# A change to a kernel

A Trainium2 kernel in Tile. Each change is traced through the code before it is run; then its result is given, and at the end why.

## The inputs

From the reference program:

~~~python
D_MODEL = 1024
BATCH = 1
SEQ = 512
DEPTH = 2
N_EVEN = (DEPTH + 1) // 2
N_ODD = DEPTH // 2
HEAD_DIM = 64
ATT_HEADS = D_MODEL // (2 * HEAD_DIM)
ATT_WIDTH = ATT_HEADS * HEAD_DIM
ROPE_DIM = HEAD_DIM // 4
ROPE_THETA = 500000.0
DILATED_BRANCHES = ((128, 1), (512, 4), (2048, 16))
ATT_BLOCK = 128
NEG_INF = -1e30
SSM_WIDTH = D_MODEL - ATT_WIDTH
SSM_GROUP = 16
SSM_GROUPS = SSM_WIDTH // SSM_GROUP
SSM_STATE = 64
EVEN_IN = 3 * ATT_WIDTH + SSM_WIDTH
LRU_WIDTH = D_MODEL
LRU_BLOCKS = 4
LRU_BLOCK_DIM = LRU_WIDTH // LRU_BLOCKS
CONV_WIDTH = 4
RG_C = 8.0
FFN_HIDDEN = -(-8 * D_MODEL // (3 * 256)) * 256
NORM_EPS = 1e-6
kernel_name = 'hybrid_dilated_attn_s5_rglru_block'
~~~

The reference program's inputs, by name, type and shape:

~~~text
x: float32 [1, 512, 1024]
positions: int32 [1, 512]
norm_mix_pre: float32 [2, 1024]
norm_mix_post: float32 [2, 1024]
norm_ffn_pre: float32 [2, 1024]
norm_ffn_post: float32 [2, 1024]
ev_w_in: float32 [1, 1024, 2048]
ev_w_out: float32 [1, 1024, 1024]
s5_a_re: float32 [1, 32, 64]
s5_a_im: float32 [1, 32, 64]
s5_log_dt: float32 [1, 32]
s5_b_re: float32 [1, 32, 64, 16]
s5_b_im: float32 [1, 32, 64, 16]
s5_c_re: float32 [1, 32, 16, 64]
s5_c_im: float32 [1, 32, 16, 64]
s5_d: float32 [1, 32, 16]
s5_w_glu: float32 [1, 512, 512]
od_w_in: float32 [1, 1024, 2048]
od_w_out: float32 [1, 1024, 1024]
rg_conv_w: float32 [1, 4, 1024]
rg_conv_b: float32 [1, 1024]
rg_w_r: float32 [1, 4, 256, 256]
rg_b_r: float32 [1, 1024]
rg_w_i: float32 [1, 4, 256, 256]
rg_b_i: float32 [1, 1024]
rg_lam: float32 [1, 1024]
ffn_w_gate: float32 [2, 1024, 2816]
ffn_w_up: float32 [2, 1024, 2816]
ffn_w_down: float32 [2, 2816, 1024]
~~~

## The kernel

This version passes the check below. Parts that the changes do not touch are left out, as marked.

~~~python
import heapq
import math
from contextlib import ExitStack
import numpy as np
import concourse.bass as bass
import concourse.tile as tile
from concourse import mybir
from concourse._compat import with_exitstack
F32 = mybir.dt.float32
F32R = mybir.dt.float32r
I32 = mybir.dt.int32
AF = mybir.ActivationFunctionType
ALU = mybir.AluOpType
PSUM = bass.MemoryType.PSUM
DRAM = bass.MemoryType.DRAM
P = 128
S = 512
D = 1024
NF = D // P
NT = S // P
HID = 2816
NH = HID // P
HEADS = 8
HD = 64
RH = 8
EPS = 1e-6
SG = 32
SP = 64
CH = 16
TC = 8
NK = S // TC
MAGIC = 12582912.0
S5_FIRST = 18000.0
S5_STEP = 7800.0
EV_TAIL = 4
EXTRA = 10
NORM_CS = (1400.0, 3000.0)
NORM_BC = (1500.0, 3000.0)
NORM_F = 1000.0
NDVE = 1
AT_D = 2
GLU_G = 10
GLU_P = 13
TURN = 9000.0
# ... lines 45 to 48 left out
def _split_const(v, bits):
    m, e = math.frexp(v)
    return math.ldexp(math.floor(math.ldexp(m, bits)), e - bits)
TWO_PI = 2.0 * math.pi
# ... lines 53 to 55 left out
PI_F = float(np.nextafter(np.float32(math.pi), np.float32(0)))
C_ID = 0
C_PERM = C_ID + P
C_BIAS = C_PERM + P
C_JR = C_BIAS + 512
C_FREQ = C_JR + 9
C_EYE16 = C_FREQ + RH
C_N = C_EYE16 + CH
# ... lines 64 to 79 left out
def hybrid_trunk(
    ctx: ExitStack,
    tc: tile.TileContext,
    x, positions, norm_mix_pre, norm_mix_post, norm_ffn_pre, norm_ffn_post,
# ... lines 84 to 87 left out
):
    nc = tc.nc
    dve, act, pool = nc.vector, nc.scalar, nc.gpsimd
    sb = ctx.enter_context(tc.tile_pool(name="sb", bufs=1))
    psum = ctx.enter_context(tc.tile_pool(name="psum", bufs=1, space=PSUM))
    dr = ctx.enter_context(tc.tile_pool(name="dr", bufs=1, space=DRAM))
    def dump(name, ap):
        if dbg is not None and name in dbg:
            nc.sync.dma_start(dbg[name], ap)
    sets = {}
    def share(**kw):
        for k, v in kw.items():
            sets[k] = list(v)
    def bank(name, use="main"):
        q = sets[use]
        q.append(q.pop(0))
        return psum.tile([P, 512], F32, tag=f"bank{q[-1]}", name=name)
    def side(name):
        return bank(name, "side")
# ... lines 107 to 110 left out
    def start(gen, delay=0.0):
        heapq.heappush(steps, (clock[0] + delay, seq[0], gen))
        seq[0] += 1
    def step_one():
        due, _, gen = heapq.heappop(steps)
        clock[0] = max(clock[0], due)
        try:
            start(gen, next(gen))
        except StopIteration:
            pass
    def tick():
        while steps and steps[0][0] <= clock[0]:
            step_one()
    def drain():
        while steps:
            step_one()
    in_order = [False]
    pe_order = [False]
    ready = set()
    def seq_of(ins):
        if in_order[0]:
            tc.keep_in_program_order(ins)
    class Products:
        def matmul(self, o, lhsT, rhs, start, stop):
            self.pin(nc.tensor.matmul(o, lhsT=lhsT, rhs=rhs, start=start, stop=stop))
            n = 1
            for s in rhs.shape[1:]:
                n *= s
            clock[0] += max(n, 128) * 4 / 2.4 if rhs.dtype == F32 else n / 2.4
        def pin(self, ins):
            if in_order[0] or pe_order[0]:
                tc.keep_in_program_order(ins)
        def transpose(self, o, i, ident):
            self.pin(nc.tensor.transpose(o, i, ident))
            clock[0] += P * 2 / 2.4
    pe = Products()
    HT = S // 2
    HS = [slice(0, HT), slice(HT, S)]
    places = [(sb, f"w{i}") for i in range(22)]
    retired = set()
    def place(nm, dtype, base=None):
        p = next(p for p in places if base is None or p[0] is base)
        places.remove(p)
        return p[0].tile([P, S], dtype, tag=p[1], name=nm), p
    def give(ps):
        places.extend(p for p in ps if p not in retired)
    def shaped(t, n):
        return t.rearrange("p (k n) -> p k n", n=n)
    class Raw:
        def __init__(self, nk, n, nm, src=None, base=None):
            self.n, self.step = n, S // n
            self.parts, self.places = [], []
            for i in range(0, nk, self.step):
                t, p = place(f"wraw_{nm}_{i}", F32, base)
                self.parts.append(shaped(t, n))
                self.places.append(p)
                if src is not None:
                    nc.sync.dma_start(self.parts[-1], src[:, i:i + self.step])
        def free(self):
            give(self.places)
    class Chunk:
        def __init__(self, raw, nm, alloc=None, view=None, base=None):
            n, self.step = raw.n, raw.step
            self.places, self.parts = [], []
            for i, src in enumerate(raw.parts):
                pair = []
                for q in ("hi", "lo"):
                    if alloc is not None:
                        t = alloc(f"w{q}_{nm}_{i}")
                    else:
                        t, p = place(f"w{q}_{nm}_{i}", F32R, base)
                        self.places.append(p)
# ... lines 183 to 185 left out
                if view is None:
                    act.activation(hi, src, AF.Copy)
                    dve.tensor_tensor(lo, src, hi.bitcast(F32), op=ALU.subtract)
                else:
                    for j in range(self.step):
                        r = src[:, j].rearrange("p (q g c) -> p q g c", g=8, c=CH)
                        act.activation(view(hi[:, j]), r, AF.Copy)
                        dve.tensor_tensor(view(lo[:, j]), r, view(hi[:, j]).bitcast(F32), op=ALU.subtract)
                give(raw.places[i:i + 1])
        def __call__(self, k):
            hi, lo = self.parts[k // self.step]
            return hi[:, k % self.step], lo[:, k % self.step]
        def free(self):
            give(self.places)
    def wchunk(src, nk, n, nm, **kw):
        return Chunk(Raw(nk, n, nm, src), nm, **kw)
    def wcols(w, c0, nk, nm, **kw):
        return wchunk(w[:, c0:c0 + P].rearrange("(k p) n -> p k n", p=P), nk, P, nm, **kw)
    def wrows(w, k0, nk, c0, nm, **kw):
        return wchunk(w[k0 * P:(k0 + nk) * P, c0:c0 + 512].rearrange("(k p) n -> p k n", p=P), nk, 512, nm, **kw)
    def wrows_cg(w, k0, nk, c0, nm, **kw):
        raw = Raw(nk, 512, nm)
        for k in range(nk):
            nc.sync.dma_start(raw.parts[k][:, 0], w[(k0 + k) * P:(k0 + k + 1) * P, c0:c0 + 512].rearrange(
                "(g c) n -> c g n", c=CH))
        return Chunk(raw, nm, **kw)
    def mm3(o, a, bhi, blo, first, last):
        ahi, alo = a
        pe.matmul(o, lhsT=ahi, rhs=bhi, start=first, stop=False)
        pe.matmul(o, lhsT=ahi, rhs=blo, start=False, stop=False)
        pe.matmul(o, lhsT=alo, rhs=bhi, start=False, stop=last)
        tick()
    cst = sb.tile([P, C_N], F32, name="cst")
    nc.sync.dma_start(cst[:, 0:P], consts[:, 0:P])
    tab_cm = tc.tile_pool(name="s5tab", bufs=1)
    tabp = tab_cm.__enter__()
    first_cm = tc.tile_pool(name="first", bufs=1)
    fp = first_cm.__enter__()
    xtok = [fp.tile([P, D], F32, name=f"xtok{t}") for t in range(NT)]
    vecs = [fp.tile([SP, P], F32, name=f"vec{i}") for i in range(2)]
    def load_x(t):
        nc.sync.dma_start(xtok[t], x[0, t * P:(t + 1) * P, :])
    vcol = {}
    def load_vecs(i, lst):
        row = 0
        for nm, ap in lst:
            f = ap.flatten_outer_dims() if len(ap.shape) > 2 else ap
            n = int(np.prod(ap.shape)) // P
            nc.sync.dma_start(vecs[i][row:row + n, :], f.rearrange("a (b c) -> (a b) c", c=P))
            vcol[nm] = i * SP + row
            row += n
        assert row == SP
    def s5_loads():
        rows = fp.tile([SG, 4, SP], F32, name="s5rows")
# ... lines 240 to 242 left out
        drow = fp.tile([SG, CH], F32, name="s5drow")
        nc.sync.dma_start(drow, s5_d[0])
        dt = fp.tile([P, SG], F32, name="s5dt0")
        nc.sync.dma_start(dt, s5_log_dt.partition_broadcast(P))
        cc = [fp.tile([P, 4, 2, SP], F32, name=f"s5cc{i}") for i in range(2)]
# ... lines 248 to 261 left out
    posi = sb.tile([NT, P], I32, name="posi")
# ... lines 263 to 265 left out
    ones = sb.tile([P, P], F32, name="ones")
    dve.memset(ones, 1.0)
    neghalf = sb.tile([P, NT], F32, name="neghalf")
    dve.memset(neghalf, -0.5)
    halfpi = sb.tile([P, 1], F32, name="halfpi")
    dve.memset(halfpi, math.pi / 2)
    sgn = sb.tile([P, 1], F32, name="sgn")
    dve.memset(sgn[0:SP], 1.0)
    dve.memset(sgn[SP:P], -1.0)
    cols = sb.tile([P, P], F32, name="cols")
    def turn_vecs(i):
        b = side(f"vps{i}")
        pe.transpose(b[:, 0:SP], vecs[i], ident[0:SP, 0:SP])
        dve.tensor_copy(cols[:, i * SP:(i + 1) * SP], b[:, 0:SP])
    def col(nm, i):
        r = vcol[nm] + i
        return cols[:, r:r + 1]
    turn_vecs(0)
    def rstd_of(ssum, n, nm, mark=lambda ins: None):
        t = sb.tile([P, n], F32, tag="rs_t", bufs=2, name=f"rst_{nm}")
        y = sb.tile([P, n], F32, tag="rs_y", bufs=2, name=f"rsy_{nm}")
        mark(dve.tensor_scalar(t, ssum, 1.0 / D, EPS, op0=ALU.mult, op1=ALU.add))
        mark(pool.tensor_tensor(y, t, neghalf[:, 0:n], op=ALU.pow))
        return y
    def col_sums(srcs, t0, n, nm, use="side"):
        b = bank(f"cs_{nm}", use)
        for t in range(n):
            ss = srcs(t0 + t)
            for i, s in enumerate(ss):
                pe.matmul(b[:, t:t + 1], lhsT=s, rhs=ones[:, 0:1], start=(i == 0), stop=(i == len(ss) - 1))
        return b[:, 0:n]
    def bcast_row(r, n, nm, use="side"):
        b = bank(f"bc_{nm}", use)
        for t in range(n):
            pe.matmul(b[:, t * P:(t + 1) * P], lhsT=r[:, t:t + 1].to_broadcast([P, P]), rhs=ident, start=True, stop=True)
        return b[:, 0:n * P]
    def bcast_sb(r, nm, use="side"):
        b = bcast_row(r, NT, nm, use)
        o = sb.tile([P, S], F32, tag="bcast", bufs=1, name=f"bcs_{nm}")
        act.activation(o, b, AF.Copy)
        return o
    xT = [sb.tile([P, S], F32, tag="xT", bufs=NF, name=f"xT_{f}") for f in range(NF)]
    def xg_tiles(nm):
        return ([sb.tile([P, S], F32R, tag="xh", bufs=NF, name=f"xh_{nm}{f}") for f in range(NF)],
                [sb.tile([P, S], F32R, tag="xl", bufs=NF, name=f"xl_{nm}{f}") for f in range(NF)])
    def pre_rstd(nm):
        accs = []
        for f in (0, 4, 1, 5, 2, 6, 3, 7):
            eng = dve if f < NF // 2 else pool
            if f % (NF // 2) == 0:
                accs.append(sb.tile([P, S], F32, tag="sqacc", bufs=2, name=f"sqacc_{nm}{f}"))
                act.activation(accs[-1], xT[f], AF.Square)
            else:
                q = sb.tile([P, S], F32, tag="sq", bufs=2, name=f"sq_{nm}{f}")
# ... lines 320 to 323 left out
    def out_proj(wget, ks, yh, yl, pname, layer, nm, otile, gname, glayer, ntail, tail_alloc, early):
        n = len(ks)
        o = []
        acc = sb.tile([P, S], F32, tag="sqacc", bufs=2, name=f"oacc_{nm}")
# ... lines 328 to 336 left out
        for i in range(4):
# ... lines 338 to 341 left out
            else:
                q = sb.tile([P, S], F32, tag="sq", bufs=2, name=f"osq_{nm}{i}")
# ... lines 344 to 365 left out
            def srcs(t):
                return [acc[:, t * P:(t + 1) * P], acc2[h][:, t % 2 * P:(t % 2 + 1) * P]]
# ... lines 368 to 373 left out
            def split_lo():
                f = late.pop(0)
                seq_of(dve.scalar_tensor_tensor(xl[f][:, HS[h]], xT[f][:, HS[h]], col(gname, glayer * NF + f),
                                                xh[f][:, HS[h]].bitcast(F32), op0=ALU.mult, op1=ALU.subtract))
# ... lines 378 to 394 left out
        for h in range(2):
            for i in range(4):
# ... lines 397 to 402 left out
                q = sb.tile([P, HT], F32, tag="sqh", bufs=2, name=f"oqs_{nm}{h}{i}")
# ... lines 404 to 415 left out
    def rows_of(w):
        return lambda k, c0, nm, **kw: wrows(w, k, 2, c0, nm, **kw)
    def x_split(src, h, l, g):
        act.activation(h, src, AF.Copy, scale=g)
        dve.scalar_tensor_tensor(l, src, g, h.bitcast(F32), op0=ALU.mult, op1=ALU.subtract)
    NFIRST = 4
    def first_cols(lst, nm):
        return [wcols(w, c0, NF, f"{nm}{i}", base=sb) for i, (w, c0) in enumerate(lst[:NFIRST])]
# ... lines 424 to 452 left out
    def run(gen, mid):
        next(gen)
        mid()
        for _ in gen:
            pass
    def ffn_cols(layer):
        return [(w[layer], n * P) for n in range(NH) for w in (ffn_w_gate, ffn_w_up)]
    def ffn_up(layer, xh, xl, first, nm, hp):
# ... lines 461 to 463 left out
        HK = NF // 2
        def mid():
            env["rb"] = bcast_sb(pre_rstd(nm), nm, "mid")
        def gated(gt, ut, n):
            dve.tensor_tensor(gt, gt, env["rb"], op=ALU.mult)
            act.activation(gt, gt, AF.Silu)
            pool.tensor_tensor(ut, ut, env["rb"], op=ALU.mult)
            h = hp.tile([P, S], F32, tag=f"hh{n}", name=f"hh_{nm}{n}")
            pool.tensor_tensor(h, ut, gt, op=ALU.mult)
            hidden.append(h)
        def out_tiles(n):
            return (sb.tile([P, S], F32, tag="gt", bufs=2, name=f"gt_{nm}{n}"),
                    sb.tile([P, S], F32, tag="ut", bufs=2, name=f"ut_{nm}{n}"))
        def evac(i, b):
            n = i // 2
            if i % 2 == 0:
                env[n] = out_tiles(n)
                dve.tensor_copy(env[n][0], b)
            else:
                act.activation(env[n][1], b, AF.Copy)
        heads = gemm_cols(cols2[:NFIRST], first, xh, xl, nm, evac)
        next(heads)
        def pair_weights(n, alloc=None, base=None):
            r0, r1 = [Raw(NF, P, f"{nm}{n}{i}", cols2[2 * n + i][0][:, n * P:(n + 1) * P].rearrange(
                "(k p) n -> p k n", p=P), base=base) for i in range(2)]
            (a11, a12), (a21, a22) = r0.parts, r1.parts
            rs = Raw(NF, P, f"s_{nm}{n}", base=base)
            rt = Raw(HK, P, f"t_{nm}{n}")
            (s1, s4), (s2,) = rs.parts, rt.parts
            pool.tensor_tensor(s1, a21, a22, op=ALU.add)
            pool.tensor_tensor(s2, s1, a11, op=ALU.subtract)
            pool.tensor_tensor(a21, a11, a21, op=ALU.subtract)
            pool.tensor_tensor(s4, a12, s2, op=ALU.subtract)
            return [Chunk(t, f"{nm}{n}{q}", alloc=alloc) for t, q in ((r0, "a"), (rs, "c"), (r1, "d"), (rt, "b"))]
# ... lines 498 to 500 left out
        wa, wc, wd, wb = pair_weights(
            NFIRST // 2, lambda name: hp.tile([P, S], F32R, tag=f"hh{next(own)}", name=name), sb)
        t1 = [(xh[k][:, HS[1]], xl[k][:, HS[1]]) for k in range(HK)]
        th, tl = [], []
        for k in range(HK):
            a = hp.tile([P, S], F32, tag=f"hh{7 + k % 2}", name=f"xa_{nm}{k}")
            b = hp.tile([P, S], F32, tag=f"hh{9 + k % 2}", name=f"xb_{nm}{k}")
# ... lines 508 to 515 left out
            h = hp.tile([P, 3, HT], F32R, tag="tq", bufs=8, name=f"th_{nm}{k}")
            l = hp.tile([P, 3, HT], F32R, tag="tq", bufs=8, name=f"tl_{nm}{k}")
# ... lines 518 to 526 left out
        X = {
# ... lines 528 to 534 left out
        def product(o, w2, k0, x):
            for k in range(HK):
                mm3(o, w2(k0 + k), x[k][0], x[k][1], k == 0, k == HK - 1)
        for n in range(NFIRST // 2, NH):
# ... lines 539 to 559 left out
            e = sb.tile([P, S], F32, tag="sq", bufs=2, name=f"pu_{nm}{n}")
            e2 = sb.tile([P, S], F32, tag="sqacc", bufs=2, name=f"pv_{nm}{n}")
# ... lines 562 to 572 left out
        for n in range(NH):
            if n < 4:
                h, _ = place(f"hi_{nm}{n}", F32R, hp)
            elif n < 16:
                h = sb.tile([P, S], F32R, tag="xh" if n < 12 else "xl", bufs=NF, name=f"hi_{nm}{n}")
            else:
                h = hp.tile([P, 3, HT], F32R, tag="tq", bufs=8, name=f"hi_{nm}{n}")
# ... lines 580 to 583 left out
            else:
                l = hp.tile([P, S], F32R, tag=f"hh{n - 1}", name=f"lo_{nm}{n}")
# ... lines 586 to 589 left out
    def spare(i, name):
        return sb.tile([P, S], F32, tag="gt" if i < 2 else "ut", bufs=2, name=name)
    def ffn(layer, xh, xl, first):
        with tc.tile_pool(name=f"hid{layer}", bufs=1) as hp:
# ... lines 594 to 596 left out
            def otile(i, name):
                if i < 4:
                    return spare(i, name)
                return hp.tile([P, S], F32, tag=f"hh{i - 1}", name=name)
            free = iter([21, 0, 1, 2, *range(7, 15)])
            def alloc(name):
                return hp.tile([P, S], F32R, tag=f"hh{next(free)}", name=name)
# ... lines 604 to 607 left out
    def ffn_last(xh, xl, first):
        hp = ctx.enter_context(tc.tile_pool(name="hid1", bufs=1))
# ... lines 610 to 625 left out
        def mm(t, h, k, w2):
            hi, lo = w2(h)
            tt = slice(t * P, t * P + P)
            o = banks[t][h]
            pe.matmul(o, lhsT=hh[k][:, tt], rhs=hi, start=(k == 0), stop=False)
            pe.matmul(o, lhsT=hh[k][:, tt], rhs=lo, start=False, stop=False)
            pe.matmul(o, lhsT=hl[k][:, tt], rhs=hi, start=False, stop=(k == NH - 1))
        def wdown(k):
            return wchunk(ffn_w_down[1][k * P:(k + 1) * P, :].rearrange("p (h n) -> p h n", n=S), 2, S, f"fo{k}")
# ... lines 635 to 642 left out
        for t in range(NT):
            ss = sb.tile([P, 2], F32, tag="ss", bufs=2, name=f"ss{t}")
            ys = []
            for h in range(2):
                for j in range(ntail):
                    mm(t, h, NH - ntail + j, tw[j])
                q = sb.tile([P, S], F32, tag="sq", bufs=2, name=f"fsq{t}{h}")
                act.activation(q, banks[t][h], AF.Square, accum_out=ss[:, h:h + 1])
                y = sb.tile([P, S], F32, tag="gt" if h else "ut", bufs=2, name=f"yo{t}{h}")
                dve.tensor_tensor(y, banks[t][h], grow[h], op=ALU.mult)
                ys.append(y)
            s1 = sb.tile([P, 1], F32, tag="s1", bufs=2, name=f"s1{t}")
# ... lines 655 to 659 left out
    def wrap(pl, a, n, nm, eng=None):
        eng = eng or dve
        k = pl.tile([P, n], F32, tag=f"wr{n}{'' if eng is dve else 'p'}", bufs=1, name=f"wr_{nm}")
# ... lines 663 to 667 left out
        else:
            t = pl.tile([P, n], F32, tag=f"wt{n}", bufs=1, name=f"wt_{nm}")
# ... lines 670 to 673 left out
    def sincos(pl, a, n, nm, sscale=1.0):
        s = pl.tile([P, n], F32, name=f"sin_{nm}")
        c = pl.tile([P, n], F32, name=f"cos_{nm}")
        act.activation(s, a, AF.Sin, scale=sscale)
        dve.scalar_tensor_tensor(a, a, -1.0, a, op0=ALU.mult, op1=ALU.max)
        act.activation(c, a, AF.Sin, scale=-1.0, bias=halfpi)
        return s, c
    def exp_exact(pl, a, n, nm):
        t = pl.tile([P, n], F32, name=f"ex_t_{nm}")
        k = pl.tile([P, n], F32, name=f"ex_k_{nm}")
        e = pl.tile([P, n], F32, name=f"ex_e_{nm}")
# ... lines 685 to 696 left out
    GP = 4
    def s5_turn(lp):
# ... lines 699 to 702 left out
        d2 = fp.tile([SG, CH, 2], F32, name="s5drow2")
# ... lines 704 to 707 left out
        d = lp.tile([P, SG // GP], F32, name="s5d")
        dve.tensor_copy(d, b[:, 64:72])
        ar = fp.tile([P, SG], F32, name="s5ar")
        dve.tensor_copy(ar, b[:, 0:SG])
        ai = fp.tile([P, SG], F32, name="s5ai")
        dve.tensor_copy(ai, b[:, SG:2 * SG])
        s5_raw.update(ar=ar, ai=ai)
        T = {"d": d}
        bt = [lp.tile([P, SG, CH], F32, tag=f"s5b{i}", name=f"s5b{i}") for i in range(2)]
# ... lines 717 to 720 left out
        cT = [lp.tile([P, SG, CH], F32, name=f"s5cT{i}") for i in range(2)]
# ... lines 722 to 728 left out
    def s5_params(lp, T):
        with tc.tile_pool(name="s5t", bufs=1) as tp:
            ar, ai, dt = s5_raw["ar"], s5_raw["ai"], s5_raw["dt"]
            edt, _, _ = exp_exact(tp, dt, SG, "dt")
            lam = tp.tile([P, SG], F32, name="s5lam")
            dve.tensor_tensor(lam, ar, edt, op=ALU.mult)
            th = tp.tile([P, SG], F32, name="s5th")
# ... lines 736 to 738 left out
            def outer(o, c, r, n, eng=None):
                (eng or dve).tensor_tensor(o.rearrange("p (g j) -> p g j", j=n), c.unsqueeze(2).to_broadcast([P, SG, n]),
                                  r.unsqueeze(1).to_broadcast([P, SG, n]), op=ALU.mult)
            la = tp.tile([P, SG * 9], F32, name="s5la")
            outer(la, lam, jr, 9)
            mag, mp, ms = exp_exact(tp, la, SG * 9, "mag")
            ph = tp.tile([P, SG * 9], F32, name="s5ph")
            outer(ph, th, jr, 9)
            wrap(tp, ph, SG * 9, "ph")
            ph8 = tp.tile([P, SG], F32, name="s5ph8")
            pool.tensor_scalar(ph8, th, 8.0, None, op0=ALU.mult)
            wrap(tp, ph8, SG, "ph8", pool)
            for nm, src in (("b", ph8), ("a", None)):
                pk = tp.tile([P, SG * 9], F32, name=f"s5pk{nm}")
# ... lines 753 to 756 left out
                ph64 = tp.tile([P, SG], F32, tag="s5ph64", name=f"s5ph64{nm}")
# ... lines 758 to 762 left out
            sh = tp.tile([P, SG], F32, name="s5sh")
# ... lines 764 to 766 left out
            r8 = lp.tile([P, SG], F32, name="s5r8")
            dve.tensor_copy(r8, m3[:, :, 8])
            T["r8"] = r8
            em = tp.tile([P, SG], F32, name="s5em")
            s1 = ms.rearrange("p (g j) -> p g j", j=9)[:, :, 1]
            p1 = mp.rearrange("p (g j) -> p g j", j=9)[:, :, 1]
            nr = tp.tile([P, SG], F32, name="s5nr")
# ... lines 774 to 782 left out
            den = tp.tile([P, SG], F32, name="s5den")
            den2 = tp.tile([P, SG], F32, name="s5den2")
# ... lines 785 to 788 left out
            qr = tp.tile([P, SG], F32, name="s5qr")
            qi = tp.tile([P, SG], F32, name="s5qi")
            qt = tp.tile([P, SG], F32, name="s5qt")
# ... lines 792 to 800 left out
            a1 = lp.tile([P, SG, 9], F32, name="s5a1")
            a2 = lp.tile([P, SG, 9], F32, name="s5a2")
# ... lines 803 to 806 left out
            mr = tp.tile([P, SG, TC], F32, name="s5mr")
            mi = tp.tile([P, SG, TC], F32, name="s5mi")
            mt = tp.tile([P, SG, TC], F32, name="s5mt")
# ... lines 810 to 818 left out
            m1 = lp.tile([P, SG, TC], F32, name="s5m1")
            m2 = lp.tile([P, SG, TC], F32, name="s5m2")
# ... lines 821 to 827 left out
    def s5_tables(lp, T, pc):
        gs = slice(pc * GP, pc * GP + GP)
        gm = lp.tile([P, GP, 9, CH], F32, tag="s5gm", bufs=3, name=f"s5gm{pc}")
        tm = lp.tile([P, GP, 9, CH], F32, tag="s5tm", name=f"s5tm{pc}")
        def cb(i):
            return T["c"][i][:, gs].unsqueeze(2).to_broadcast([P, GP, 9, CH])
        def ab(n):
            return T[n][:, gs].unsqueeze(3).to_broadcast([P, GP, 9, CH])
        em = lp.tile([P, GP, CH, TC], F32, tag="s5em", bufs=3, name=f"s5em{pc}")
        tn = lp.tile([P, GP, CH, TC], F32, tag="s5tn", name=f"s5tn{pc}")
        def bb(i):
            return T["b"][i][:, gs].unsqueeze(3).to_broadcast([P, GP, CH, TC])
        def mb(n):
            return T[n][:, gs].unsqueeze(2).to_broadcast([P, GP, CH, TC])
# ... lines 842 to 847 left out
        cs = lp.tile([P, GP, 8, 8], F32, tag="s5cs", bufs=2, name=f"s5cs{pc}")
        sn = lp.tile([P, GP, 8, 8], F32, tag="s5sn", bufs=2, name=f"s5sn{pc}")
        t2 = lp.tile([P, GP, 8, 8], F32, tag="s5x4", name=f"s5t4{pc}")
        def ka(n):
            return T[n][:, gs, 0:8].unsqueeze(3).to_broadcast([P, GP, 8, 8])
        def kb(n):
            return T[n][:, gs, 0:8].unsqueeze(2).to_broadcast([P, GP, 8, 8])
# ... lines 855 to 857 left out
        t3 = lp.tile([P, GP, 8, 8], F32, tag="s5x4", name=f"s5t3{pc}")
# ... lines 859 to 861 left out
        r8 = lp.tile([P, GP, NK], F32, tag="s5r8", bufs=2, name=f"s5r8{pc}")
# ... lines 863 to 865 left out
    def s5_piece(lp, T, pc, ud, st):
        q, g0 = pc // 2, pc % 2 * GP
        if g0 == 0:
            u = lp.tile([P, 8, NK], F32, tag="s5u", bufs=3, name=f"s5u{q}")
            nc.sync.dma_start(u, ud.rearrange("(g c) (i k) -> (c i) g k", c=CH, i=TC))
            st["u", q] = u
            st["ys", q] = lp.tile([P, 8, NK], F32, tag="s5ys", bufs=2, name=f"s5ys{q}")
        u, ys = st["u", q], st["ys", q]
        em, gm, r8, cs, sn = s5_tables(lp, T, pc)
        yield S5_E
        bw = lp.tile([P, GP, P], F32, tag="s5bw", bufs=1, name=f"s5bw{pc}")
# ... lines 877 to 887 left out
        ws = lp.tile([P, 2, W4], F32, tag="s5x1", bufs=2, name=f"s5ws{pc}")
        act.activation(ws.rearrange("p h n -> p (h n)"), b, AF.Copy)
        t = lp.tile([P, 2, W4], F32, tag="s5x2", bufs=1, name=f"s5t{pc}")
        dve.tensor_tensor(t, sn.unsqueeze(1).to_broadcast([P, 2, W4]), ws[:, ::-1, :], op=ALU.mult)
        dve.tensor_tensor(ws, cs.unsqueeze(1).to_broadcast([P, 2, W4]), ws, op=ALU.mult)
        dve.tensor_tensor(ws[:, 0], ws[:, 0], t[:, 0], op=ALU.add)
        dve.tensor_tensor(ws[:, 1], ws[:, 1], t[:, 1], op=ALU.subtract)
        gs = lp.tile([P, 2, W4], F32, tag="s5x1", bufs=2, name=f"s5g{pc}")
        for h in range(2):
            dve.tensor_tensor_scan(gs[:, h], r8, ws[:, h], 0.0, op0=ALU.mult, op1=ALU.add)
        yield S5_Z
        zs = lp.tile([P, 15, CH], F32, tag="s5zs", name=f"s5zs{pc}")
        pool.memset(zs[:, 0:7], 0.0)
        b = bank(f"s5zps{pc}", "s5z")
        for g in range(GP):
            pe.matmul(b[32 * g:32 * g + 32, 0:P], lhsT=em[:, g].rearrange("p c i -> p (c i)")[:, 0:P:4],
                      rhs=gm[:, g, 0:TC, :].rearrange("p j c -> p (j c)"), start=True, stop=True)
        act.activation(zs[:, 7:].rearrange("p j c -> p (j c)"), b[:, 0:P], AF.Copy)
        dve.scalar_tensor_tensor(zs[:, 7], cst[:, C_EYE16:C_EYE16 + CH], T["d"][:, pc:pc + 1], zs[:, 7],
                                 op0=ALU.mult, op1=ALU.add)
        st["zps"] += 1
        tt = lp.tile([P, GP, P], F32, tag="s5tt", bufs=2, name=f"s5tt{pc}")
        for g in range(GP):
            z1 = zs[32 * g:32 * g + 32:2].rearrange("e l c -> e (l c)")[:, 0:P]
            nc.sync.dma_start(tt[:, g, :], bass.AP(z1.tensor, z1.offset, [list(z1.ap)[0], [CH, TC], [1, P]]))
        t = lp.tile([P, 2, W4], F32, tag="s5x2", bufs=1, name=f"s5t2{pc}")[:, 0]
        dve.tensor_tensor(t, sn, gs[:, 1], op=ALU.mult)
        dve.tensor_tensor(gs[:, 0], cs, gs[:, 0], op=ALU.mult)
        xs = lp.tile([P, GP, NK], F32, tag="s5xs", bufs=1, name=f"s5xs{pc}")
        dve.memset(xs[:, :, 0:1], 0.0)
        g3 = gs[:, 0].rearrange("p (g k) -> p g k", g=GP)
        t3 = t.rearrange("p (g k) -> p g k", g=GP)
        dve.tensor_tensor(xs[:, :, 1:NK], g3[:, :, 0:NK - 1], t3[:, :, 0:NK - 1], op=ALU.subtract)
        yield S5_Y
        yb = bank(f"s5y{pc}", "s5y")
# ... lines 923 to 928 left out
        if g0:
            yd = dr.tile([P, S], F32, name=f"yd{q}")
            nc.sync.dma_start(yd, ys.rearrange("p g k -> p (g k)"))
            y = sb.tile([P, S], F32, tag="sq" if q < 2 else "sqacc", bufs=2, name=f"s5yf{q}")
            nc.sync.dma_start(y.rearrange("p (j k) -> p j k", j=TC),
                              yd.rearrange("(j c) (g k) -> (c g) j k", c=CH, g=8))
            st["yf", q] = y
    def even_layer():
        w = ev_w_in[0]
        xh, xl = xg_tiles("m0")
        ub = [bank(f"ub{i}") for i in range(4)]
        for h in range(2):
# ... lines 941 to 957 left out
            if h == 0:
                T = s5_turn(tabp)
                turn_vecs(1)
        ssum = sb.tile([P, NT], F32, name="ssum0")
        sx = sb.tile([P, NT], F32, name="sx0")
        for t in range(NT):
            for h, s in enumerate((ssum, sx)):
                j = sb.tile([P, S], F32, tag="sq", bufs=2, name=f"xsq{t}{h}")
                act.activation(j, xtok[t][:, h * 512:(h + 1) * 512], AF.Square, accum_out=s[:, t:t + 1])
        dve.tensor_tensor(ssum, ssum, sx, op=ALU.add)
        r1 = rstd_of(ssum, NT, "m0")
        rq = sb.tile([P, NT], F32, name="rq")
        dve.tensor_scalar(rq, r1, -0.125, None, op0=ALU.mult)
        r = sb.tile([P, NT], F32, name="r0")
# ... lines 972 to 974 left out
        for q in range(4):
            up = sb.tile([P, TC, NK], F32, tag="gt" if q < 2 else "ut", bufs=2, name=f"up{q}")
            dve.tensor_tensor(up.rearrange("p i k -> p k i")[:, :, ::-1], ub[q].rearrange("p (k i) -> p k i", i=TC),
                              rb.rearrange("p (k i) -> p k i", i=TC), op=ALU.mult)
            ud = dr.tile([P, S], F32, name=f"ud{q}")
            nc.sync.dma_start(ud, up.rearrange("p i k -> p (i k)"))
# ... lines 981 to 984 left out
        with tc.tile_pool(name="even", bufs=1) as lp:
# ... lines 986 to 988 left out
    def even_body(w, xh, xl, r, rq, uds, T, lp):
        share(qkv=(4, 0, 1, 2, 3), s5z=(5,), s5w=(6,), s5y=(7,), turn=(2,))
        posf = sb.tile([P, HT], F32, tag="sqh", bufs=2, name="posf")[0:NT, 0:P]
# ... lines 992 to 994 left out
        posc = lp.tile([P, NT], F32, name="posc")
        dve.tensor_copy(posc, b[:, 0:NT])
        ang = lp.tile([P, NT * RH], F32, name="ang")
# ... lines 998 to 1000 left out
        rsn, rcs = sincos(lp, ang, NT * RH, "rope")
        st = {"zps": 0}
        for pc in range(8):
            start(s5_piece(lp, T, pc, uds[pc // 2], st), S5_FIRST + S5_STEP * pc)
        def qkv_gemm(s, at_k=lambda k: None):
            banks = [bank(f"qkv{s}{t}", "qkv") for t in range(NT)]
# ... lines 1007 to 1020 left out
            for t in range(NT):
                of = lp.tile([P, S], F32, tag="av", bufs=4, name=f"v{t}") if s == 2 else spare(t, f"qk{s}{t}")
                o = of.rearrange("p (h d) -> p h d", d=HD)
                act.activation(of, banks[t], AF.Copy, scale=(rq if s == 0 else r)[:, t:t + 1])
                ts.append(o)
                if s < 2:
# ... lines 1027 to 1029 left out
                    tm = [lp.tile([P, HEADS, RH], F32, tag=f"rp{i}", bufs=1, name=f"rp{i}_{s}{t}") for i in range(4)]
# ... lines 1031 to 1033 left out
                    dve.tensor_tensor(tm[3], t1, sbb, op=ALU.mult)
                    dve.tensor_tensor(t1, tm[0], tm[1], op=ALU.subtract)
                    dve.tensor_tensor(t2, tm[2], tm[3], op=ALU.add)
            return ts
        def turned(ts, s, out):
            yield TURN
            for hp in range(4):
                b = bank(f"tr{s}{hp}", "turn")
                for t in range(NT):
                    pe.transpose(b[:, t * P:(t + 1) * P],
                                 ts[t][:, 2 * hp:2 * hp + 2, :].rearrange("p h d -> p (h d)"), ident)
                o = lp.tile([P, S], F32, tag="qkT", bufs=8, name=f"qkT{s}{hp}")
                act.activation(o, b, AF.Copy)
                out.append(o)
                yield 700.0
        yh, yl = [], []
        late = {}
        def attention(qb, hp, ls, obs):
            nk = (qb + 1) * P
            svs = []
            for e in range(2):
                hs = slice(e * HD, e * HD + HD)
                sp = bank(f"asc{qb}{hp}{e}", "score")
                pe.matmul(sp[:, 0:nk], lhsT=qT[hp][hs, qb * P:(qb + 1) * P], rhs=kT[hp][hs, 0:nk],
                          start=True, stop=True)
                sv = sb.tile([P, S], F32, tag="xh", bufs=NF, name=f"asv{qb}{hp}{e}")
                mn = lp.tile([P, 1], F32, tag="amn", bufs=4, name=f"amn{qb}{hp}{e}")
                dve.tensor_tensor_reduce(sv[:, 0:nk], sp[:, 0:nk], cst[:, C_BIAS + 512 - nk:C_BIAS + 512], 1.0, 3e38,
                                         ALU.add, ALU.min, accum_out=mn)
                with tc.issue_after(late["gelu"]) if "gelu" in late else ExitStack():
                    late["exp"] = act.activation(sv[:, 0:nk], sv[:, 0:nk], AF.Exp, scale=-1.0, bias=mn,
                                                 accum_out=ls[:, 2 * hp + e:2 * hp + e + 1]).ins
                svs.append(sv)
            yield 1
            pts = []
            for e in range(2):
                pb = bank(f"apt{qb}{hp}{e}", "turn")
                for kb in range(qb + 1):
                    pe.transpose(pb[:, kb * P:(kb + 1) * P], svs[e][:, kb * P:(kb + 1) * P], ident)
                pt = sb.tile([P, S], F32, tag="xl", bufs=NF, name=f"apT{qb}{hp}{e}")
                if e:
                    act.activation(pt[:, 0:nk], pb[:, 0:nk], AF.Copy)
                else:
                    dve.tensor_copy(pt[:, 0:nk], pb[:, 0:nk])
                pts.append(pt)
            yield 2
            ob = obs[qb]
            for kb in range(qb + 1):
                for e in range(2):
                    pe.matmul(ob[e * HD:e * HD + HD, hp * P:(hp + 1) * P], lhsT=vt[kb][:, 2 * hp + e, :],
                              rhs=pts[e][:, kb * P:(kb + 1) * P], start=(kb == 0), stop=(kb == qb))
            if hp < 3:
                return
            rl = lp.tile([P, HEADS], F32, tag="arl", bufs=2, name=f"arl{qb}")
            dve.reciprocal(rl, ls)
            rb = bank(f"arb{qb}", "turn")
            for f in range(4):
                for e in range(2):
                    pe.matmul(rb[e * HD:e * HD + HD, f * P:(f + 1) * P],
                              lhsT=rl[:, 2 * f + e:2 * f + e + 1].to_broadcast([P, HD]), rhs=ident, start=True, stop=True)
            rs = sb.tile([P, S], F32, tag="xh", bufs=NF, name=f"ars{qb}")
            act.activation(rs, rb, AF.Copy)
            of = sb.tile([P, S], F32, tag="xh", bufs=NF, name=f"aot{qb}")
            dve.tensor_tensor(of, ob, rs, op=ALU.mult)
            qs = slice(qb * P, (qb + 1) * P)
            for f in range(4):
                o = of[:, f * P:(f + 1) * P]
                act.activation(yh[f][:, qs], o, AF.Copy)
                dve.tensor_tensor(yl[f][:, qs], o, yh[f][:, qs].bitcast(F32), op=ALU.subtract)
        qT, kT = [], []
        start(turned(qkv_gemm(0), 0, qT))
# ... lines 1105 to 1112 left out
        def scores(i):
            qb, hp = units[i]
            if qb not in lss:
                lss[qb] = lp.tile([P, HEADS], F32, tag="als", bufs=2, name=f"als{qb}")
            live[i] = attention(qb, hp, lss[qb], obs)
            next(live[i])
        def at_k(k):
            if k >= NF - AT_D:
                if k == NF - AT_D:
                    while len(kT) < 4 or st["zps"] < 8:
                        step_one()
                    share(score=(1, 5))
                scores(k - NF + AT_D)
        vt = qkv_gemm(2, at_k)
        share(turn=(0, 4), att=(2,), glu=(3, 6, 7, 0))
        for f in range(4):
            yh.append(sb.tile([P, S], F32R, tag="xl", bufs=NF, name=f"yh{f}"))
            yl.append(sb.tile([P, S], F32R, tag="gt" if f < 2 else "ut", bufs=2, name=f"yl{f}"))
        gb, yf = [], []
        def glu():
            gw = [wrows_cg(s5_w_glu[0], k0, 2, 0, f"glu{k0}", view=lambda a: a.rearrange("p (q c g) -> p q g c", g=8, c=CH))
                  for k0 in (0, 2)]
            gh, gl, ps = [], [], []
            with tc.issue_after(late["exp"]):
                for q in range(4):
                    yf.append(st["yf", q])
                    late["gelu"] = act.activation(yf[q], yf[q], AF.Gelu_apprx_tanh).ins
            for q in range(4):
                h, p = place(f"glh{q}", F32R)
                l, p2 = place(f"gll{q}", F32R)
                ps += [p, p2]
                act.activation(h, yf[q], AF.Copy)
                dve.tensor_tensor(l, yf[q], h.bitcast(F32), op=ALU.subtract)
# ... lines 1146 to 1148 left out
            for i in range(4):
                if i == 3:
                    while len(live) < len(units) or any(live.values()):
                        yield
                gb.append(bank(f"glu{i}", "glu"))
                for k in range(4):
                    mm3(gb[i], [a[:, i * P:(i + 1) * P] for a in gw[k // 2](k % 2)], gh[k], gl[k], k == 0, k == 3)
                    yield
            for w2 in gw:
# ... lines 1158 to 1160 left out
        for i in range(AT_D, len(units) + AT_D + 1):
            if i < len(units):
                scores(i)
            if i == GLU_G:
                while ("yf", 3) not in st:
                    step_one()
                next(fill)
# ... lines 1168 to 1182 left out
        for i in range(4):
            sg = lp.tile([P, S], F32, tag="s5tt", bufs=2, name=f"glsg{i}")
            act.activation(sg, gb[i], AF.Sigmoid)
            yo = lp.tile([P, S], F32, tag="s5em", bufs=3, name=f"glyo{i}")
            dve.tensor_tensor(yo.rearrange("p (k i) -> p i k", i=TC), yf[i].rearrange("p (i k) -> p i k", i=TC),
                              sg.rearrange("p (i k) -> p i k", i=TC), op=ALU.mult)
            h = lp.tile([P, S], F32R, tag="qkT", bufs=8, name=f"yh{4 + i}")
            l = lp.tile([P, S], F32R, tag="qkT", bufs=8, name=f"yl{4 + i}")
            act.activation(h, yo, AF.Copy)
            dve.tensor_tensor(l, yo, h.bitcast(F32), op=ALU.subtract)
            yh.append(h)
            yl.append(l)
        def otile(i, name):
            if i < 4:
                return lp.tile([P, S], F32, tag="s5gm" if i < 3 else "s5bw", bufs=3 if i < 3 else 1, name=name)
            return lp.tile([P, S], F32, tag="av", bufs=4, name=name)
        def wget(k, c0, nm, **kw):
            return (wrows if k < 4 else wrows_cg)(ev_w_out[0], k, 2, c0, nm, **kw)
        dead = iter([(lp, t, b) for t, b in (("s5u", 3), ("s5u", 3), ("s5ys", 2), ("s5ys", 2))] + [(lp, t, 1) for t in ("s5tm", "s5tn")]
                    + [(tabp, t, 1) for t in ("s5b0", "s5b1")])
        def alloc(name):
            pl, tag, bufs = next(dead)
            return pl.tile([P, S], F32R, tag=tag, bufs=bufs, name=name)
        return out_proj(wget, list(range(NF)), yh, yl, "p0", 0, "mo0", otile, "g1", 0, EV_TAIL,
                        alloc, lambda: first_cols(ffn_cols(0), "f0"))
    def odd_cols():
        return [(od_w_in[0], f * P) for f in range(NF)]
    def odd_layer(xh, xl, first):
        with tc.tile_pool(name="odd", bufs=1) as lp:
            return odd_body(xh, xl, first, lp)
    def odd_body(xh, xl, first, lp):
        w = od_w_in[0]
        lam = cols[:, vcol["lam"]:vcol["lam"] + NF]
        la = lp.tile([P, NF], F32, name="la")
        dve.scalar_tensor_tensor(la, lam, -1.0, lam, op0=ALU.mult, op1=ALU.min)
        le, _, _ = exp_exact(lp, la, NF, "lam")
        l2 = lp.tile([P, NF], F32, name="l2")
        dve.tensor_scalar(l2, le, 2.0, None, op0=ALU.add)
        dve.reciprocal(l2, l2)
        dve.tensor_tensor(le, le, l2, op=ALU.mult)
        dve.tensor_tensor(l2, le, le, op=ALU.mult)
        lt = lp.tile([P, NF], F32, name="lt")
# ... lines 1225 to 1228 left out
        sp8 = lp.tile([P, NF], F32, name="sp8")
        nsp8 = lp.tile([P, NF], F32, name="nsp8")
# ... lines 1231 to 1236 left out
        def mid():
            env["rb"] = bcast_sb(pre_rstd("m1"), "m1", "mid")
        def conv(f, b):
            xp = lp.tile([P, S + 3], F32, tag="xp", bufs=2, name=f"xp{f}")
            dve.memset(xp[:, 0:3], 0.0)
            dve.tensor_tensor(xp[:, 3:], b, env["rb"], op=ALU.mult)
            c = lp.tile([P, S], F32, tag="xc", bufs=NF, name=f"xc{f}")
            act.activation(c, xp[:, 3:], AF.Identity, scale=col("cw", 3 * NF + f), bias=col("cb", f))
            for j in range(3):
                dve.scalar_tensor_tensor(c, xp[:, j:j + S], col("cw", j * NF + f), c, op0=ALU.mult, op1=ALU.add)
            h = lp.tile([P, S], F32R, tag="ch", bufs=NF, name=f"ch{f}")
            l = lp.tile([P, S], F32R, tag="cl", bufs=NF, name=f"cl{f}")
            act.activation(h, c, AF.Copy)
            dve.tensor_tensor(l, c, h.bitcast(F32), op=ALU.subtract)
            xc.append(c)
            ch.append(h)
# ... lines 1253 to 1258 left out
        def gates(blk):
# ... lines 1260 to 1263 left out
            for n in range(2):
                f = blk * 2 + n
                for i, bn in enumerate(("br", "bi")):
# ... lines 1267 to 1270 left out
                    if i == 0:
                        t = lp.tile([P, S], F32, tag="gr", bufs=NF, name=f"gr{f}")
                        gr.append(t)
                    else:
                        t = sb.tile([P, S], F32, tag="ut", bufs=2, name=f"gi{f}")
                    last["sig"] = act.activation(t, b, AF.Sigmoid, bias=col(bn, f)).ins
                pool.tensor_tensor(xc[f], xc[f], t, op=ALU.mult)
            w2.free()
        def recurrence():
            with tc.issue_after(last["sig"]):
                for f in range(NF):
                    a = lp.tile([P, S], F32, tag="ga", bufs=NF, name=f"ga{f}")
                    act.activation(a, gr[f], AF.Exp, scale=nsp8[:, f:f + 1])
                    last["exp"] = act.activation(gr[f], gr[f], AF.Tanh, scale=sp8[:, f:f + 1]).ins
                    al.append(a)
            with tc.issue_after(last["exp"]):
                for f in range(NF):
                    m = sb.tile([P, S], F32, tag="sq", bufs=2, name=f"lm{f}")
                    pool.tensor_tensor(m, al[f], al[f], op=ALU.mult)
                    dve.scalar_tensor_tensor(gr[f], m, 1.0, gr[f], op0=ALU.add, op1=ALU.mult)
                    last["sqrt"] = act.activation(gr[f], gr[f], AF.Sqrt).ins
            for f in range(NF):
                dve.tensor_tensor(gr[f], gr[f], xc[f], op=ALU.mult)
                dve.tensor_tensor_scan(xc[f], al[f], gr[f], 0.0, op0=ALU.mult, op1=ALU.add)
        def gate_product(f):
            w2 = wcols(w, D + f * P, NF, f"gg{f}")
            b = bank(f"gg{f}")
            for k in range(NF):
                mm3(b, w2(k), xh[k], xl[k], k == 0, k == NF - 1)
            w2.free()
            return b
        def gate_out(f, b):
            g = sb.tile([P, S], F32, tag="gt", bufs=2, name=f"gg{f}")
            dve.tensor_tensor(g, b, env["rb"], op=ALU.mult)
            with tc.issue_after(last["sqrt"]):
                act.activation(g, g, AF.Gelu_apprx_tanh)
            dve.tensor_tensor(g, g, xc[f], op=ALU.mult)
            h = lp.tile([P, S], F32R, tag="ch", bufs=NF, name=f"y1h{f}")
            l = lp.tile([P, S], F32R, tag="cl", bufs=NF, name=f"y1l{f}")
            act.activation(h, g, AF.Copy)
            dve.tensor_tensor(l, g, h.bitcast(F32), op=ALU.subtract)
            yh.append(h)
            yl.append(l)
# ... lines 1314 to 1324 left out
        def otile(i, name):
            if i < 4:
                return spare(i, name)
            return lp.tile([P, S], F32, tag="gr", bufs=NF, name=name)
        free = iter(["ga"] * 8 + ["xc"] * 4)
        def alloc(name):
            return lp.tile([P, S], F32R, tag=next(free), bufs=NF, name=name)
# ... lines 1332 to 1345 left out
_INS = ['x', 'positions', 'norm_mix_pre', 'norm_mix_post', 'norm_ffn_pre', 'norm_ffn_post',
# ... lines 1347 to 1349 left out
_OUTS = [((1, 512, 1024), 'float32')]
def kernel(**inputs):
# ... lines 1352 to 1358 left out
    for name, a in [(n, inputs[n]) for n in _INS] + [("consts", _constants())]:
        a = _np.ascontiguousarray(a)
        arrays[f"in_{name}_dram"] = a
        args.append(nc.dram_tensor(f"in_{name}_dram", a.shape, _mybir.dt.from_np(a.dtype), kind="ExternalInput").ap())
    for i, (shape, dtype) in enumerate(_OUTS):
        dt = _mybir.dt.from_np(_np.dtype(dtype))
        args.append(nc.dram_tensor(f"out_{i}_dram", shape, dt, kind="ExternalOutput").ap())
    with _tile.TileContext(nc, schedule_with_timeline_sim=True) as tc:
        hybrid_trunk(tc, *args)
    r = _run(nc, [arrays], core_ids=[0])
# ... lines 1369 to 1371 left out
~~~

## The check

Each version is built for the chip and then run in the instruction-level simulator with its race detector on. The run must end, and the outputs must be finite and agree with the reference within bounds. A version can fail by a data race, a semaphore race, a deadlock, NaN or inf, wrong values, a read of memory that it has not written, or a refusal by the build. The simulator fills memory that was never written with NaN and refuses most reads of bytes that still belong to an earlier tile. Tile gives a tile its slot at its first write; tiles of one tag take their slots in the order in which the code first writes them, while other ready work may be reordered; a deadlock over slots is found when the kernel is built. The race detector takes semaphore waits and drains, with what follows from them, as order. Queue order serves between TensorE's matmuls and transposes, except in the row-tile case below; on another engine it does not order a compute instruction's write after an earlier compute instruction's read, whatever the distance. It also counts as data races, when nothing orders them, two engines on one PSUM bank and 32-partition quadrant, reads included; two matmuls from different row tiles of one tiling mode into one bank and quadrant; and two Pool instructions in which different Q7 cores both read or both write the same 16 partitions, the cores being counted from each operand's start partition. A wait on an engine's compute instruction covers its earlier compute instructions. Most reads of SBUF or PSUM bytes last written under another tensor's name are refused, padding included.

## Change 1, to the kernel above

~~~diff
--- before.py
+++ after.py
@@ -46,6 +46,8 @@
 S5_E = 6000.0
 S5_Y = 8000.0
 S5_Z = 6000.0
+GELU_A = 0.7978845608028654
+GELU_B = 0.044715
 def _split_const(v, bits):
     m, e = math.frexp(v)
     return math.ldexp(math.floor(math.ldexp(m, bits)), e - bits)
@@ -1047,7 +1049,6 @@
                 out.append(o)
                 yield 700.0
         yh, yl = [], []
-        late = {}
         def attention(qb, hp, ls, obs):
             nk = (qb + 1) * P
             svs = []
@@ -1060,9 +1061,8 @@
                 mn = lp.tile([P, 1], F32, tag="amn", bufs=4, name=f"amn{qb}{hp}{e}")
                 dve.tensor_tensor_reduce(sv[:, 0:nk], sp[:, 0:nk], cst[:, C_BIAS + 512 - nk:C_BIAS + 512], 1.0, 3e38,
                                          ALU.add, ALU.min, accum_out=mn)
-                with tc.issue_after(late["gelu"]) if "gelu" in late else ExitStack():
-                    late["exp"] = act.activation(sv[:, 0:nk], sv[:, 0:nk], AF.Exp, scale=-1.0, bias=mn,
-                                                 accum_out=ls[:, 2 * hp + e:2 * hp + e + 1]).ins
+                act.activation(sv[:, 0:nk], sv[:, 0:nk], AF.Exp, scale=-1.0, bias=mn,
+                               accum_out=ls[:, 2 * hp + e:2 * hp + e + 1])
                 svs.append(sv)
             yield 1
             pts = []
@@ -1133,11 +1133,16 @@
             gw = [wrows_cg(s5_w_glu[0], k0, 2, 0, f"glu{k0}", view=lambda a: a.rearrange("p (q c g) -> p q g c", g=8, c=CH))
                   for k0 in (0, 2)]
             gh, gl, ps = [], [], []
-            with tc.issue_after(late["exp"]):
-                for q in range(4):
-                    yf.append(st["yf", q])
-                    late["gelu"] = act.activation(yf[q], yf[q], AF.Gelu_apprx_tanh).ins
             for q in range(4):
+                y = st["yf", q]
+                t = lp.tile([P, S], F32, tag="s5tt", bufs=2, name=f"gel{q}")
+                pool.tensor_tensor(t, y, y, op=ALU.mult)
+                dve.scalar_tensor_tensor(t, t, 1.0 / GELU_B, y, op0=ALU.add, op1=ALU.mult)
+                act.activation(t, t, AF.Exp, scale=-2.0 * GELU_A * GELU_B)
+                dve.tensor_scalar(t, t, 1.0, None, op0=ALU.add)
+                dve.reciprocal(t, t)
+                pool.tensor_tensor(y, y, t, op=ALU.mult)
+                yf.append(y)
                 h, p = place(f"glh{q}", F32R)
                 l, p2 = place(f"gll{q}", F32R)
                 ps += [p, p2]
@@ -1182,7 +1187,9 @@
         share(side=(6, 7), main=(1, 2, 3, 4, 5, 0))
         for i in range(4):
             sg = lp.tile([P, S], F32, tag="s5tt", bufs=2, name=f"glsg{i}")
-            act.activation(sg, gb[i], AF.Sigmoid)
+            act.activation(sg, gb[i], AF.Exp, scale=-1.0)
+            dve.tensor_scalar(sg, sg, 1.0, None, op0=ALU.add)
+            dve.reciprocal(sg, sg)
             yo = lp.tile([P, S], F32, tag="s5em", bufs=3, name=f"glyo{i}")
             dve.tensor_tensor(yo.rearrange("p (k i) -> p i k", i=TC), yf[i].rearrange("p (i k) -> p i k", i=TC),
                               sg.rearrange("p (i k) -> p i k", i=TC), op=ALU.mult)
~~~

### Trace

1. The diff, hunk by hunk.
- Hunk 1 adds the Python constants `GELU_A` and `GELU_B`; no buffer.
- Hunk 2 removes the dictionary `late`.
- Hunk 3 removes `tc.issue_after(late["gelu"])` around the attention `Exp`; operands `sv`, `mn`, `ls` are unchanged.
- Hunk 4 removes `tc.issue_after(late["exp"])` and four `Gelu_apprx_tanh`. It adds, per q, a tile `gel{q}` of [128, 512] fp32 in pool `lp`, tag `s5tt`, bufs 2, with two Pool, three VectorE and one ScalarE instruction. `y` (`s5yf{q}`, tags `sq`, `sqacc`) is rewritten in place.
- Hunk 5 replaces `Sigmoid` of PSUM bank `gb[i]` with `Exp`, add 1 and `reciprocal` in `glsg{i}`, tag `s5tt`.

2. Does any use of `late` remain? The printed uses in `even_body` are those in `attention` and those in `glu`, and all go. The `late.pop(0)` in `out_proj` belongs to another function's scope. Lines 1105 to 1112, 1146 to 1148, 1158 to 1160 and 1168 to 1182 are left out. No printed line names the removed dictionary.

3. Which waits go with the removed blocks? `issue_after` added order-only edges on ScalarE: Gelu after the latest `Exp`, later `Exp` after the last Gelu. They grouped table sets. The `Exp` reads `sv` and `mn`, written by `tensor_tensor_reduce`; the Gelu read `yf[q]`, written by a DMA. The two share no bytes, and Tile derives each data wait from the tile's access history. Only scheduling freedom is gained.

4. Is the algebra right? The line `scalar_tensor_tensor(t, t, 1.0 / GELU_B, y, op0=ALU.add, op1=ALU.mult)` computes (in0 op0 scalar) op1 in1, as in `(m, 1.0, gr[f], add, mult)` of `recurrence`. So t = (y² + 1/B)·y. The `Exp` argument is −2AB·(y³ + y/B) = −2A(y + B·y³) = −2u. Then 1/(1 + e^(−2u)) = 0.5(1 + tanh u), and y times it is the tanh GELU. At y = 1: t = 23.364, scale −0.071355, argument −1.6671, exp 0.1888, reciprocal 0.8412, the known value. Hunk 5 gives 1/(1 + e^(−x)), the sigmoid. The formulas agree.

5. Does the tag `s5tt` hold the new tiles? `tt` is [128, 4, 128] fp32, 2048 bytes per partition; `gel{q}` is 512 × 4 = 2048 bytes; bufs is 2 in both. No growth. Code order of the tag: `s5tt0` to `s5tt7`, `gel0` to `gel3`, `glsg0` to `glsg3`. `glu` first runs at `next(fill)`, after `while ("yf", 3) not in st: step_one()`. That key is set at the end of piece 7, and pieces start 7800 apart with equal yields, so all eight `tt` tiles and their readers precede `gel0` in the code. `gel0` takes a slot once `s5tt6` is released and `gel1` once `s5tt7` is. `gel2` needs `gel0` released: its last reader is `pool.tensor_tensor(y, y, t, op=ALU.mult)`, which needs only `s5yf0` and its own chain. `glsg0` needs `gel2` released, and reads `gb[0]`, which already depends on all four q. The readers of `tt` sit in lines 923 to 928, left out. No cycle appears in the printed lines.

6. Is each tile written before it is read? `gel{q}` is written whole by `pool.tensor_tensor(t, y, y, op=ALU.mult)` first. `y` is filled whole by the DMA from `yd`. `sg` is written whole by the `Exp` before the add reads it. Every byte read has a writer under its own name.

7. Are the operands legal? Both Pool instructions use SBUF only: `y` in `sb`, `t` in `lp`. All operands start at partition 0 and span 128, so each Q7 core meets the same 16 partitions in every Pool instruction, and the two-input VectorE instruction has both inputs in one quadrant. In hunk 5 ScalarE alone reads `gb[i]`, as the sigmoid did; the VectorE additions touch SBUF. The chain Pool, VectorE, ScalarE, VectorE, VectorE, Pool is read-after-write on one tile at each link, and the final write of `y` follows VectorE's read of `y` as a tracked write-after-read. The nearest printed Pool instructions before them, the `zs` memsets, are on other tiles.

8. Can the new `Exp` overflow? fp32 ends near e^88.72. For hunk 4 this needs −0.071355·(y³ + 22.364·y) > 88.72, so |y|³ + 22.364·|y| > 1243. At |y| = 10 the sum is 1223.6; at 10.1 it is 1256.2. Any y below about −10.06 gives inf in `gel{q}`. The Trainium skill, page "ScalarE: Activation LUTs", states that `Exp` overflows far on the positive side. After it, inf + 1 is inf, the reciprocal is 0 and y·0 is −0, so the output stays finite, but an inf exists on the way. The old `Gelu_apprx_tanh` made none.

9. How large is y? It is the S5 output before the GLU, 512 × 512 = 262144 values. The input `u` is a projection of an RMS-normalised row (`ub[q]` times `rb`), of order 1 under a fan-in scale. The skip term is d·u (`T["d"]` added on the diagonal of `zs`), plus the state term. With d and u both unit normal, y < −10.06 needs, for example, |d| near 3 and |u| near 3.4; the tail of such a product falls roughly as e^(−|y|), about 5·10⁻⁶ on one side, which gives about one value among 262144 before the state term widens the spread. With d near 1, the largest |y| is near 5 plus the state term, and no overflow occurs. The body of `setup_inputs` is not printed, so this stays open.

10. For hunk 5 an inf needs `gb[i]` < −88.7. The logits sum 512 GELU outputs of order 1 against weights; under a fan-in scale they are of order 1. This is remote.

11. Precision: the same skill page gives `Exp` a budget of 400 ULP against 40 for sigmoid, a relative error under 5·10⁻⁵, damped further by the reciprocal. The bounds of the check are not stated; an error of this size is unlikely to exceed them.

12. Weighing. Slots, order, legality and algebra close in steps 2 to 7. The riskiest new access is the first write of `gel0` into a slot of `s5tt`, closed by `while ("yf", 3) not in st: step_one()`. No fault is certain. The one open fault is the inf of step 8, which depends on a single input below −10.06 and vanishes before the output through `dve.reciprocal(t, t)`. It needs both a heavy tail in y and a check on intermediate values. The forecast is a pass, with inf on the way as the main alternative.

Verdict before the run: it passes the check (chance of passing: 62 in 100).

### Result

The version produced NaN or inf.

~~~text
NonfiniteError: dt.float32@gel0_2400_set:[[512, 128], [1, 512]]_acted has 1 nonfinite elements, 0.00152587890625%
~~~

## Trying a fix

Step 8 found this fault: `gel0_2400_set` is the tile `gel0`, `[512, 128], [1, 512]` its shape, `acted` its `Exp`, and 1 of 65536 elements is 0.0015 percent. A repair can bound the argument before `Exp`; the `Exp` of `gb[i]` in step 10 gets the same kind of bound.

~~~diff
--- before.py
+++ after.py
@@ -1139,4 +1139,5 @@
                 pool.tensor_tensor(t, y, y, op=ALU.mult)
                 dve.scalar_tensor_tensor(t, t, 1.0 / GELU_B, y, op0=ALU.add, op1=ALU.mult)
+                dve.tensor_scalar(t, t, -1000.0, None, op0=ALU.max)
                 act.activation(t, t, AF.Exp, scale=-2.0 * GELU_A * GELU_B)
                 dve.tensor_scalar(t, t, 1.0, None, op0=ALU.add)
@@ -1188,5 +1189,6 @@
         for i in range(4):
             sg = lp.tile([P, S], F32, tag="s5tt", bufs=2, name=f"glsg{i}")
-            act.activation(sg, gb[i], AF.Exp, scale=-1.0)
+            dve.tensor_scalar(sg, gb[i], -80.0, None, op0=ALU.max)
+            act.activation(sg, sg, AF.Exp, scale=-1.0)
             dve.tensor_scalar(sg, sg, 1.0, None, op0=ALU.add)
             dve.reciprocal(sg, sg)
~~~

With t at least -1000 the argument is at most 71.4, and `Exp` gives about 1e31; for `gb[i]` it is at most 80, about 5.5e34. Both are finite, and so are the reciprocals. Where the bound acts, the outputs are below 1e-28 in size, so values hold. No tile is added; VectorE now reads PSUM bank `gb[i]` in place of ScalarE, under a tracked wait. A hidden accuracy miss or race remains the small risk. Chance of passing: 88 in 100.

The patched version passed the check.

The run confirms that the bound on `t` removes the inf in `gel0`; the patched version was not run on a chip. The patch cures the fault and gives up only one more VectorE instruction in each chain. The bound on `gb[i]` was not tested alone, so the need for it is not proven. "`[512, 128], [1, 512]` its shape" is inexact: these are [step, count] pairs, and the shape is 128 × 512.

## Why change 1 failed

The deciding rule comes from the message: a nonfinite activation result in an intermediate tile fails the run, whatever `dve.reciprocal(t, t)` would make of it. The check's list names "NaN or inf" apart from the bounds on the outputs. Before the change, `AF.Gelu_apprx_tanh` took y directly, so no cubic was fed to an exponential.

Under IEEE arithmetic the reciprocal of inf gives 0 and the output is right, so likely only the checker objects. No run shows what VectorE's reciprocal returns for inf, so the chip case is unsettled.

The trace in hindsight. Step 8 found the line and the threshold. Step 12 went wrong: "It needs both a heavy tail in y and a check on intermediate values." The second condition was treated as open, although the check lists "NaN or inf" among the ways a version fails without confining it to the outputs, and the message shows that an intermediate tile counts. Only the tail was open. Step 9 had itself put "about one value among 262144" beyond the threshold for unit-normal d and u, before the state term. With an unclamped cubic feeding `Exp` and an expected count near one under that assumption, 62 in 100 for a pass was too high. The body of `setup_inputs` is not printed, so the tail could be estimated but not proved.

Step 8 also stated "the reciprocal is 0" as fact. That is IEEE arithmetic, which no run tested for VectorE. In the patched version both arguments of `Exp` are bounded, so nothing rests on it.

To carry over. When a change rewrites a bounded or near-linear activation such as sigmoid or GELU as `Exp` plus a reciprocal, solve for the input at which the argument exceeds 88.72 and compare it with the tail over all elements. An inf that an activation writes into an intermediate tile fails this check even where later lines would cancel it.
